# A change to a kernel

A Trainium2 kernel in raw Bass. Each change is traced through the code before it is run; then its result is given, and at the end why.

## The inputs

From the reference program:

~~~python
D_MODEL = 1024
BATCH = 1
SEQ = 512
DEPTH = 1
DEC_BATCH = 8
DEC_SEQ = 8
PAST_LEN = 256
PAGE_SIZE = 128
N_HEADS = 8
HEAD_DIM = 64
ATT_WIDTH = N_HEADS * HEAD_DIM
D_SSM = D_MODEL // 2
GROUP_CH = 16
N_GROUPS = D_SSM // GROUP_CH
SSM_STATE = 64
D_FF = 4 * D_MODEL
PLE_DIM = 256
Q_BLOCK = 128
RMS_EPS = 1e-6
DT_MIN = 1e-3
DT_MAX = 1e-1
SB_BIAS_INIT = -6.0
IN_WIDTH = 3 * ATT_WIDTH + D_SSM + 2 * D_MODEL
kernel_name = "hybrid_s5_stickbreaking_decoder_step"
~~~

The reference program's inputs, by name, type and shape:

~~~text
x_prompt: float32 [1, 512, 1024]
x_sample: float32 [8, 8, 1024]
p_prompt: float32 [1, 1, 512, 256]
p_sample: float32 [1, 8, 8, 256]
cache_k: float32 [1, 20, 128, 8, 64]
cache_v: float32 [1, 20, 128, 8, 64]
state_ssm: float32 [1, 8, 32, 64, 2]
page_table: int32 [8, 2]
g_mix: float32 [1, 1024]
w_in: float32 [1, 1024, 4096]
g_q: float32 [1, 64]
g_k: float32 [1, 64]
sb_bias: float32 [1, 8]
w_attn_out: float32 [1, 512, 1024]
ssm_a_re: float32 [1, 32, 64]
ssm_a_im: float32 [1, 32, 64]
ssm_log_dt: float32 [1, 32]
ssm_b_re: float32 [1, 32, 64, 16]
ssm_b_im: float32 [1, 32, 64, 16]
ssm_c_re: float32 [1, 32, 16, 64]
ssm_c_im: float32 [1, 32, 16, 64]
ssm_d: float32 [1, 512]
w_glu_val: float32 [1, 512, 1024]
w_glu_gate: float32 [1, 512, 1024]
w_out: float32 [1, 1024, 1024]
g_mlp: float32 [1, 1024]
w_up: float32 [1, 1024, 4096]
w_down: float32 [1, 4096, 1024]
g_ple: float32 [1, 1024]
w_ple: float32 [1, 256, 1024]
w_ple_gate: float32 [1, 1024, 1024]
~~~

## The kernel

This version passes the check below. Parts that the changes do not touch are left out, as marked.

~~~python
from contextlib import ExitStack
import numpy as np
import concourse.bass as bass
from concourse import mybir
ALU = mybir.AluOpType
ACT = mybir.ActivationFunctionType
F32 = mybir.dt.float32
F32R = mybir.dt.float32r
I32 = mybir.dt.int32
P = 128
D = 1024
KT = D // P
TP = 512
SB, ST = 8, 8
TS = SB * ST
T = TP + TS
HT = T // 2
H, HD = 8, 64
AW = H * HD
AT = AW // P
NPG, PG = 2, 128
DFF = 4096
PLE = 256
G, GC, NS = 32, 16, 64
GP = G // 2
CH = 8
NCH = T // CH
NPC = TP // CH
EPS = 1e-6
NPAGE, NVNEW = 10, 4
UW = 1024
NRAW, NSPLIT = 5, 3
TOK = [(128 * i, 128) for i in range(4)] + [(TP, TS)]
PI = float(np.pi)
# ... lines 35 to 37 left out
MAGIC = 12582912.0
ZOFF = {0: 0, 1: 512, 3: 896, 2: 1024}
ZW = 1280
SZW = 3 * 512
# ... lines 42 to 59 left out
DENSE = 4
LASTBANK = 6
def schedule_of(units):
    ev, jobs, uses = [], {}, [0] * 7
    n, dense = [0], [0]
    def job(name, place):
        jobs[name] = (place, uses[place])
        uses[place] += 1
    def dense_job(name):
        job(name, DENSE + dense[0] % 2)
        dense[0] += 1
    def event(*name, place=None):
        ev.append(name)
        if place is not None:
            job(name if len(name) > 1 else name[0], place)
    def unit(k=1):
        for _ in range(k):
            event("unit", n[0])
            for j in range(units[n[0]][3]):
                dense_job(("m", n[0], j))
            n[0] += 1
# ... lines 81 to 133 left out
    unit(4)
    for t in range(5):
        event("vout", t, place=t % 4)
    jobs["z_before"] = tuple(uses[:6])
    event("pairqk", 0)
    event("z", 0)
    event("z", 1)
    event("pairqk", 1)
    event("lsplit", 0)
    for h in range(H):
        if h % 2 == 0:
            event("pairv", h // 2)
        event("cum", h)
        if h < H - 1:
            event("lsplit", h + 1)
        event("wsplit", h)
        if h + 2 < H:
            event("z", h + 2)
            if h % 2 and h + 3 < H:
                event("pairqk", (h + 3) // 2)
        event("av", h, place=LASTBANK if h % 2 else 3)
    event("sz")
    for j in range(SB * NPG):
        event("skt", j)
        dense_job(("skt", j))
        if j == 7:
            unit()
    event("sl")
    unit(3)
    event("lsplit", H)
    event("scum")
    event("ysplit")
    unit()
    event("sav", place=3)
    event("merge")
# ... lines 169 to 209 left out
class Count:
    def __init__(self):
        self.made, self.waited, self.last = {}, {}, None
    def up(self, sem):
        self.made[sem] = self.made.get(sem, 0) + 1
        self.last = (sem, self.made[sem])
        return sem
    def upto(self, sem, count):
        self.last = (sem, count)
        return sem
    def next(self, sem):
        self.waited[sem] = self.waited.get(sem, 0) + 1
        return self.waited[sem]
def build(nc, i, o):
# ... lines 224 to 226 left out
    with ctx:
        def semaphore(name):
            return ctx.enter_context(nc.semaphore(name))
        def ring(name, slots):
            return [semaphore(f"{name}{slot}") for slot in range(slots)]
        ident_ready = semaphore("ident_ready")
        consts_ready = semaphore("consts_ready")
        gmix_in = semaphore("gmix_in")
        params_in = semaphore("params_in")
        sd_ready = semaphore("sd_ready")
        xn_ready = semaphore("xn_ready")
        h_hi = semaphore("h_hi")
        h_lo = semaphore("h_lo")
        w_hi = semaphore("w_hi")
        w_lo = semaphore("w_lo")
        act_hi = semaphore("act_hi")
        act_lo = semaphore("act_lo")
        sq_ready = semaphore("sq_ready")
        sq_used = semaphore("sq_used")
        nrm_ready = semaphore("nrm_ready")
        dt_ready = semaphore("dt_ready")
        theta_ready = semaphore("theta_ready")
        trig_ready = semaphore("trig_ready")
        s5_powers = semaphore("s5_powers")
        s5_bb = semaphore("s5_bb")
        ca_ready = semaphore("ca_ready")
        gnat_ready = semaphore("gnat_ready")
        vs_ready = semaphore("vs_ready")
        vs_spilled = semaphore("vs_spilled")
        t_in = semaphore("t_in")
        scanned = semaphore("scanned")
        fo_ready = semaphore("fo_ready")
        qk_hi = semaphore("qk_hi")
        qk_lo = semaphore("qk_lo")
        v_hi = semaphore("v_hi")
        v_lo = semaphore("v_lo")
        z_ready = semaphore("z_ready")
        z_abs = semaphore("z_abs")
        l_ready = semaphore("l_ready")
        L_raw = semaphore("L_raw")
        L_masked = semaphore("L_masked")
        L_hi = semaphore("L_hi")
        L_ready = semaphore("L_ready")
        cum_ready = semaphore("cum_ready")
        z_free = semaphore("z_free")
        w_masked = semaphore("w_masked")
        W_hi = semaphore("W_hi")
        w_ready = semaphore("w_ready")
        o_hi = semaphore("o_hi")
        table_in = semaphore("table_in")
        brow_in = semaphore("brow_in")
        qb_ready = semaphore("qb_ready")
        kt_used = semaphore("kt_used")
        vb_used = semaphore("vb_used")
        y_hi = semaphore("y_hi")
        y_lo = semaphore("y_lo")
        gl_sig = semaphore("gl_sig")
        mg_ready = semaphore("mg_ready")
        mg_hi = semaphore("mg_hi")
        mg_lo = semaphore("mg_lo")
        mg_done = semaphore("mg_done")
        xf_ready = semaphore("xf_ready")
        ms_sq = semaphore("ms_sq")
        ms_used = semaphore("ms_used")
        hs_ready = semaphore("hs_ready")
        hid_hi = semaphore("hid_hi")
        hid_lo = semaphore("hid_lo")
        pT_hi = semaphore("pT_hi")
        ysg_ready = semaphore("ysg_ready")
        yf_ready = semaphore("yf_ready")
        stored = semaphore("stored")
        act_steps = semaphore("act_steps")
        dve_steps = semaphore("dve_steps")
        pool_steps = semaphore("pool_steps")
# ... lines 301 to 311 left out
        def sb(name, shape, dt=F32):
            return ctx.enter_context(nc.sbuf_tensor(name, shape, dt))
# ... lines 314 to 323 left out
        bias = sb("bias", [P, H])
# ... lines 325 to 328 left out
        def placed(offset, name, shape, dt=F32):
            with ExitStack() as s:
                if offset:
                    s.enter_context(nc.sbuf_tensor(f"below_{name}", [P, offset // 4], F32))
                return s.enter_context(nc.sbuf_tensor(name, shape, dt))
        yact = placed(0, "yact", [P, AT, T])
        oT = [placed(9216 * (1 + n), f"oT{n}", [P, AT, T], F32R) for n in range(2)]
        qk = placed(27648, "qk", [P, 2, AT, T])
# ... lines 337 to 345 left out
        UT = placed(58880, "UT", [P, G, NCH])
# ... lines 347 to 349 left out
        CA = placed(77312, "CA", [P, 2, GP, CH + 1, GC])
        GT = placed(95744, "GT", [P, 2, GP, P])
        Tm = placed(95744, "Tm", [P, G, P])
        at = 112128
        def small(name, shape, dt=F32):
            nonlocal at
            t = placed(at, name, shape, dt)
            at += 4 * int(np.prod(shape[1:]))
            return t
# ... lines 359 to 381 left out
        khi, klo, qhi, qlo, vhi, vlo = pr
        Lsp, t1, t2 = [], [], []
# ... lines 384 to 392 left out
        pti = placed(122368, "pti", [1, SB * NPG], I32)
# ... lines 394 to 398 left out
        R = placed(0, "R", [P, KT, T])
# ... lines 400 to 413 left out
        banks = ctx.enter_context(nc.psum_tensor("banks", [P, 4, 512], F32))
        dense = ctx.enter_context(nc.psum_tensor("dense", [P, 2, 2, 512], F32))
        gates_d = nc.dram_tensor("gates_spill", [16, P, T], F32, kind="Internal").ap()
        vs_d = nc.dram_tensor("vs_spill", [GC, G, P], F32, kind="Internal").ap()
        def bank(job):
            if jobs[job][0] == LASTBANK:
                return dense[:, 1, 1, :]
            return banks[:, jobs[job][0], :]
        def dplace(job):
            return dense[:, jobs[job][0] - DENSE]
        def prod(job):
            return dplace(job)[:, :, 0:HT]
        def halves(ap):
            return ap.rearrange("p (a n) -> p a n", a=2)
        def f32(ap):
            return ap.bitcast(F32)
        def wsrc(u):
            kind, m, nk, nm = units[u]
            name, row, col = {
                "q": ("w_in", 0, 0), "k": ("w_in", 0, AW), "v": ("w_in", 0, 2 * AW), "u": ("w_in", 0, 3 * AW),
                "gate": ("w_in", 0, 4 * AW), "attn": ("w_attn_out", 0, 0), "val": ("w_glu_val", 0, 0),
                "glu": ("w_glu_gate", 0, 0), "out": ("w_out", 0, 0), "up": ("w_up", 0, 0),
                "down": ("w_down", 512 * (m // 8), 0), "ple": ("w_ple", 0, 0), "pgate": ("w_ple_gate", 0, 0)}[kind]
            col += 128 * (m % 8 if kind == "down" else m)
            w = i[name][0][row:row + 128 * nk, col:col + 128 * nm]
            return w.rearrange("(k p) m -> p k m", p=P)
        def wview(t, slot, u):
            return t[:, slot, :].rearrange("p (k m) -> p k m", k=units[u][2])
        def last_job(u):
            return ("m", u, units[u][3] - 1)
        FIRST = {}
        for n, u in enumerate(units):
            FIRST.setdefault(u[0], n)
        def full_of(job):
            return psum_full[jobs[job][0]]
        def free_of(job):
            return psum_free[jobs[job][0]]
        def full(job):
            return full_of(job), jobs[job][1] + 1
        def read(job):
            return free_of(job), jobs[job][1] + 1
        def used_before(job):
            return jobs[job][1] > 0
        def free(job):
            return free_of(job), jobs[job][1]
# ... lines 459 to 482 left out
            def weights(u):
                if u >= NRAW:
                    sync.wait_ge(w_lo, u - NRAW + 1)
                dst = wview(wraw, u % NRAW, u)
                sync.dma_start(dst, wsrc(u)).then_inc(raw_in[u % NRAW], 16)
            def tokens(t):
                t0, n = TOK[t]
                src = i["x_prompt"][0][t0:t0 + n, :] if t < 4 else i["x_sample"].rearrange("b s d -> (b s) d")
                sync.dma_start(xtok[0:n, t, :], src).then_inc(x_in[t], 16)
            def load_page(n):
                j, cache = n % (SB * NPG), i["cache_k" if n < SB * NPG else "cache_v"]
                page = sync.value_load(pti[0:1, j:j + 1], min_val=0, max_val=cache.shape[1] - 1)
                sync.dma_start(pages[:, n % NPAGE, :],
                               cache[0][bass.ds(page, 1)].rearrange("a r h d -> (a r) (h d)")).then_inc(page_in[n % NPAGE], 16)
# ... lines 497 to 514 left out
        N_PARAMS = 13 + 2 * 5
        @block.gpsimd
        def _(pool):
            count = Count()
            out_dmas = [0]
            def store(dst, src):
                pool.dma_start(dst, src).then_inc(stored, 16)
                out_dmas[0] += 1
            def tt(out, in0, in1, op):
                return nc.gpsimd.tensor_tensor(out=out, in0=in0, in1=in1, op=op)
# ... lines 525 to 557 left out
            def powers(lo, hi, n, part, step=1):
                v = pw_[:, part, lo:hi, :].rearrange("q k p -> q p k")
                if step < 0:
                    v = v[:, :, ::-1]
                return v.unsqueeze(3).to_broadcast([P, GP, n, GC])
            def gates_in(j):
                for slot in range(2):
                    pool.wait_ge(gate_out[slot], 16 * (j + 5))
                for which in range(2):
                    src = gates_d[8 * which + 2 * j:8 * which + 2 * j + 2].rearrange("m p t -> p m t")
                    pool.dma_start(gl[:, j % 2, which], src).then_inc(gl_in[j % 2], 16)
            def load_vnew(b):
                pool.dma_start(vnew[:, b % NVNEW, :], vtok[ST * b:ST * b + ST, 4, :]).then_inc(vnew_in[b % NVNEW], 16)
            def load_x2(t):
                t0, n = TOK[t]
                src = i["x_prompt"][0][t0:t0 + n, :] if t < 4 else i["x_sample"].rearrange("b s d -> (b s) d")
                pool.dma_start(xtok2[0:n, t % 2, :], src).then_inc(x2_in[t % 2], 16)
            def load_p(t):
                t0, n = TOK[t]
                src = i["p_prompt"][0, 0][t0:t0 + n, :] if t < 4 else i["p_sample"][0].rearrange("b s d -> (b s) d")
                pool.dma_start(ptok[0:n, t % 2, :], src).then_inc(p_in[t % 2], 16)
            for e in schedule:
                k, a = e[0], e[1:]
                if k == "s5big" and a[0] == 0:
# ... lines 582 to 588 left out
                    pool.wait_ge(*count.last)
                    tt(CA[:, 0], tm[0][:], tm[1][:], ALU.subtract).then_inc(count.up(pool_steps), 1)
                    pool.wait_ge(*count.last)
                    tt(tm[0][:], prr, ci, ALU.mult).then_inc(count.up(pool_steps), 1)
                    tt(tm[1][:], pri, cr, ALU.mult).then_inc(count.up(pool_steps), 1)
                    pool.wait_ge(*count.last)
                    tt(tm[0][:], tm[0][:], tm[1][:], ALU.add).then_inc(count.up(pool_steps), 1)
                    pool.wait_ge(*count.last)
                    nc.gpsimd.tensor_scalar(CA[:, 1], tm[0][:], -1.0, None, ALU.mult).then_inc(count.up(ca_ready), 1)
                    pool.wait_ge(*count.last)
                if k == "s5big":
# ... lines 600 to 612 left out
                    nc.gpsimd.tensor_tensor(out=gnat[:], in0=tm[0][:, :, 0:CH, :], in1=tm[1][:, :, 0:CH, :],
                                           op=ALU.subtract if part == 0 else ALU.add).then_inc(count.up(gnat_ready), 1)
                elif k == "vd":
                    pool.wait_ge(vs_ready, 1)
# ... lines 617 to 624 left out
                elif k == "tload":
                    for p in range(2):
                        for n in range(4):
                            pool.wait_ge(*full(("s", n, p)))
                    nc.gpsimd.memset(Tm[:], 0.0).then_inc(count.up(pool_steps), 1)
                    pool.wait_ge(*count.last)
                    pool.wait_ge(vs_spilled, 16)
                    for n in range(CH):
                        pool.dma_start(Tm[GC * n:GC * n + GC, :, GC * n:P],
                                      vs_d[:, :, 0:P - GC * n]).then_inc(t_in, 16)
                elif k == "pairqk" and a[0] == 0:
                    pool.dma_start(pti[:, :], i["page_table"].rearrange("b (n o) -> o (b n)", o=1)).then_inc(table_in, 16)
                elif k == "sfinal":
                    pool.wait_ge(*read("sfinal"))
                    store(o["ssm_sample"].rearrange("a b (p g) s i -> (a b p) (g s i)", g=2), sst[:, 0, :])
                    store(o["ssm_prompt"].rearrange("a b (p g) s i -> (a b p) (g s i)", g=2), sst[0:GP, 1, :])
                elif k == "vout":
                    t = a[0]
                    t0, n = TOK[t]
                    pool.wait_ge(*read(("vout", t)))
                    store(o["v_prompt"].rearrange("a b s h d -> (a b s) (h d)")[t0:t0 + n, :] if t < 4
                          else o["v_sample"].rearrange("a b s h d -> (a b s) (h d)"), vtok[0:n, t, :])
                elif k == "unit" and units[a[0]][0] == "gate":
                    m = units[a[0]][1]
                    pool.wait_ge(*read(("m", a[0], 0)))
                    pool.dma_start(gates_d[m], gst[:, m % 2, :]).then_inc(gate_out[m % 2], 16)
                elif k == "z":
                    pool.wait_ge(L_raw, a[0] + 1)
                    for b in range(4):
                        v = t2[a[0] % 2][:, ZOFF[b]:ZOFF[b] + P]
                        nc.gpsimd.affine_select(out=v, in_=v, compare_op=ALU.is_gt, fill=0.0, base=0,
                                                pattern=[[1, P]], channel_multiplier=-1).then_inc(count.up(L_masked), 1)
                elif k == "cum":
# ... lines 658 to 661 left out
                                                pattern=[[1, P]], channel_multiplier=-1).then_inc(count.up(w_masked), 1)
                elif k == "sz":
                    pool.dma_start(sbr[:, :], i["sb_bias"]).then_inc(brow_in, 16)
                    pool.wait_ge(*full(("av", H - 1)))
                    for b in range(NVNEW):
                        load_vnew(b)
                elif k == "sl":
                    pool.wait_ge(L_raw, H + 1)
                    v = t2[0][0:ST, 1024:SZW].rearrange("p (c t) -> p c t", t=ST)
                    nc.gpsimd.affine_select(out=v, in_=v, compare_op=ALU.is_gt, fill=0.0, base=0,
                                            pattern=[[0, 64], [1, ST]], channel_multiplier=-1).then_inc(count.up(L_masked), 1)
                elif k == "scum":
                    pool.wait_ge(z_free, H + 1)
# ... lines 675 to 712 left out
            pool.wait_ge(stored, 16 * out_dmas[0])
        def piece_list(h):
            return [(P, 0, ZW)] if h < H else [(P, 0, 1024), (ST, 1024, SZW)]
        def zflat(h, rows, c0, c1):
            if h % 2:
                return dense[0:rows, :, :, :].rearrange("p a b c -> p (a b c)")[:, c0:c1]
            return banks[0:rows, 0:3, :].rearrange("p b c -> p (b c)")[:, c0:c1]
        def sample_out(h2):
            v = bank("sav").rearrange("q (b p h t) -> q h p b t", b=SB, p=AT, h=2)
            return v[64 * h2:64 * h2 + 64, h2]
        def sample_cols(t, h2):
            return t[64 * h2:64 * h2 + 64, :, TP:T].rearrange("q p (b t) -> q p b t", t=ST)
        @block.scalar
        def _(scalar):
            count = Count()
            def split(u):
                if u >= len(units):
                    return
                scalar.wait_ge(raw_in[u % NRAW], 16 * (u // NRAW + 1))
                if u >= NSPLIT:
                    scalar.wait_ge(*full(last_job(u - NSPLIT)))
                nc.scalar.copy(whi[:, u % NSPLIT, :], wraw[:, u % NRAW, :]).then_inc(count.up(w_hi), 1)
            def feed(m, w):
                scalar.wait_ge(xf_ready, count.next(xf_ready))
                nc.scalar.copy(act[0][:, m, :], xf[:, m % 2, :]).then_inc(count.up(act_hi), 1)
                if m >= 2:
                    scalar.wait_ge(ms_used, (KT - 1) * (w - 1) + m - 1)
                elif w == 2:
                    scalar.wait_ge(*full(("ms", 0, "b")))
                nc.scalar.activation(sq[:, m % 2, :], R[:, m, :], ACT.Square).then_inc(count.up(ms_sq), 1)
# ... lines 743 to 799 left out
            for e in schedule:
# ... lines 801 to 822 left out
                elif k == "s5small":
# ... lines 824 to 829 left out
                    scalar.wait_ge(*count.last)
                    nc.scalar.activation(ta[3][:], ta[0][:], ACT.Sin, scale=-1.0, bias=halfpi[:, :]).then_inc(
                        count.up(trig_ready), 1)
                elif k == "unit":
                    unit_out(a[0])
                    split(a[0] + NSPLIT)
                elif k == "qkrstd":
                    for half in range(2):
                        scalar.wait_ge(*full(f"qs{half}"))
                        nc.scalar.activation(nrm[:, HT * half:HT * half + HT], banks[0:16, half, 0:HT], ACT.Sqrt,
                                                 scale=1.0 / HD, bias=eps[0:16, :]).then_inc(count.upto(*read(f"qs{half}")), 1)
                elif k in ("kout", "vout"):
                    t = a[0]
# ... lines 843 to 847 left out
                    dst = kst[0:n, t % 2, :] if k == "kout" else vtok[0:n, t, :]
                    nc.scalar.copy(dst, bank(e)[0:n, :]).then_inc(count.upto(*read(e)), 1)
                elif k == "ut":
                    q, half = a
# ... lines 852 to 870 left out
                elif k == "yt":
                    q, half = a
                    scalar.wait_ge(*full(e))
                    dst = yact[:, q, :].rearrange("p (n j) -> p j n", j=CH)[:, 4 * half:4 * half + 4, :]
                    nc.scalar.activation(dst, bank(e)[:, 0:4 * NCH].rearrange("p (j n) -> p j n", j=4),
                                             ACT.Gelu_apprx_tanh).then_inc(count.upto(*read(e)), 1)
                elif k == "pairqk":
                    p = a[0]
                    if p:
                        scalar.wait_ge(z_ready, 2 * p)
                    else:
                        scalar.wait_ge(*read(("vout", 3)))
                        scalar.wait_ge(*read(("vout", 4)))
                    nc.scalar.copy(khi[:], qk[:, 1, p, 0:TP]).then_inc(count.up(qk_hi), 1)
                    nc.scalar.copy(qhi[:], qk[:, 0, p, 0:TP]).then_inc(count.up(qk_hi), 1)
                elif k == "pairv":
                    p = a[0]
                    if p:
                        scalar.wait_ge(*full(("av", 2 * p - 1)))
                    nc.scalar.copy(vhi[:].rearrange("s (b c) -> s b c", b=4),
                                   vtok[:, 0:4, P * p:P * p + P]).then_inc(count.up(v_hi), 1)
                elif k in ("z", "sl"):
                    h = a[0] if k == "z" else H
                    t = t1[h % 2]
                    scalar.wait_ge(z_abs, h + 1)
                    for rows, c0, c1 in piece_list(h):
                        nc.scalar.activation(t[0:rows, c0:c1], t[0:rows, c0:c1], ACT.Exp).then_inc(
                            count.up(act_steps), 1)
                    scalar.wait_ge(*count.last)
                    for rows, c0, c1 in piece_list(h):
                        nc.scalar.activation(t[0:rows, c0:c1], t[0:rows, c0:c1], ACT.Ln, bias=1.0).then_inc(
                            count.up(l_ready if c1 > 1024 else act_steps), 1)
                elif k == "lsplit":
                    h = a[0]
                    scalar.wait_ge(L_masked, 4 * h + 4 if h < H else 4 * H + 1)
                    if h >= 2:
                        scalar.wait_ge(*full(("av", h - 2)))
                    for rows, c0, c1 in piece_list(h):
                        nc.scalar.copy(Lsp[h % 2][0][0:rows, c0:c1], t2[h % 2][0:rows, c0:c1]).then_inc(
                            count.up(L_hi if c1 > 1024 else act_steps), 1)
                elif k in ("cum", "scum"):
# ... lines 912 to 914 left out
                    for rows, c0, c1 in piece_list(h):
                        nc.scalar.activation(t1[h % 2][0:rows, c0:c1], zflat(h, rows, c0, c1), ACT.Exp, **kw).then_inc(
                            count.up(z_free if c1 > 1024 else act_steps), 1)
                elif k == "wsplit":
                    h = a[0]
                    scalar.wait_ge(w_masked, 4 * h + 4)
                    nc.scalar.copy(Lsp[h % 2][0][:, 0:ZW], t1[h % 2][:, 0:ZW]).then_inc(count.up(W_hi), 1)
                elif k == "av":
                    h = a[0]
                    r = 64 * (h % 2)
                    scalar.wait_ge(*full(e))
                    nc.scalar.copy(oT[0][r:r + 64, h // 2, 0:TP], bank(e)[r:r + 64, :]).then_inc(count.up(o_hi), 1)
                elif k == "skt":
                    j = a[0]
                    scalar.wait_ge(*full(e))
                    if j > 1:
                        scalar.wait_ge(kt_used, j - 1)
                    nc.scalar.copy(KTb[:, j % 2, :], dplace(e)[:, 0, :]).then_inc(count.upto(*read(e)), 1)
                elif k == "sav":
                    scalar.wait_ge(*full("sav"))
                    for h2 in range(2):
                        nc.scalar.copy(sample_cols(oT[0], h2), sample_out(h2)).then_inc(count.up(o_hi), 1)
                elif k == "ysplit":
                    nc.scalar.copy(yh[0][:], yact[:]).then_inc(count.up(y_hi), 1)
                elif k == "xT":
                    t, half = a
# ... lines 941 to 944 left out
                elif k == "msinv" and a[0] == 1:
                    for half, ab in enumerate("ab"):
                        scalar.wait_ge(*full(("ms", 1, ab)))
                        nc.scalar.activation(inv[:, HT * half:HT * half + HT], banks[:, half, 0:HT], ACT.Sqrt,
                                                 scale=1.0 / D, bias=eps[:, :]).then_inc(count.upto(*read(("ms", 1, ab))), 1)
                elif k == "pT":
                    t = a[0]
                    t0, n = TOK[t]
                    scalar.wait_ge(*full(e))
                    nc.scalar.copy(pT[0][:, :, t0:t0 + n], bank(e)[:, 0:2 * P].rearrange("p (k n) -> p k n", k=2)[:, :, 0:n]).then_inc(count.up(pT_hi), 1)
                elif k == "yout":
                    m = a[0]
                    scalar.wait_ge(*full(("yout", m, "a")))
                    nc.scalar.copy(ytok[:, 0:4, P * m:P * m + P], banks[:, 2, :].rearrange("p (t c) -> p t c", t=4)).then_inc(count.upto(*read(("yout", m, "a"))), 1)
                    scalar.wait_ge(*full(("yout", m, "b")))
                    nc.scalar.copy(ytok[0:TS, 4, P * m:P * m + P], banks[0:TS, 3, 0:P]).then_inc(count.upto(*read(("yout", m, "b"))), 1)
        @block.vector
        def _(vector):
            count = Count()
            def tt(out, in0, in1, op):
                return nc.vector.tensor_tensor(out=out, in0=in0, in1=in1, op=op)
            def cmul(out_re, out_im, a_re, a_im, b_re, b_im, s1, s2):
                tt(out=s1, in0=a_re, in1=b_re, op=ALU.mult).then_inc(count.up(dve_steps), 1)
                tt(out=s2, in0=a_im, in1=b_im, op=ALU.mult).then_inc(count.up(dve_steps), 1)
                vector.wait_ge(*count.last)
                tt(out=out_re, in0=s1, in1=s2, op=ALU.subtract).then_inc(count.up(dve_steps), 1)
                vector.wait_ge(*count.last)
                tt(out=s1, in0=a_re, in1=b_im, op=ALU.mult).then_inc(count.up(dve_steps), 1)
                tt(out=s2, in0=a_im, in1=b_re, op=ALU.mult).then_inc(count.up(dve_steps), 1)
                vector.wait_ge(*count.last)
                tt(out=out_im, in0=s1, in1=s2, op=ALU.add).then_inc(count.up(dve_steps), 1)
                vector.wait_ge(*count.last)
            def lower(lo, whole, hi):
                return nc.vector.tensor_tensor(out=lo, in0=whole, in1=f32(hi), op=ALU.subtract)
            def split(u):
                if u < len(units):
                    vector.wait_ge(w_hi, u + 1)
                    lower(wlo[:, u % NSPLIT, :], wraw[:, u % NRAW, :], whi[:, u % NSPLIT, :]).then_inc(
                        count.up(w_lo), 1)
            def feed(m, w):
                vector.wait_ge(*count.last)
                nc.vector.tensor_scalar(xf[:, m % 2, :], R[:, m, :], gains[:, w, m:m + 1], None, ALU.mult).then_inc(count.up(xf_ready), 1)
                vector.wait_ge(act_hi, KT * (w - 1) + m + 1)
                lower(act[1][:, m, :], xf[:, m % 2, :], act[0][:, m, :]).then_inc(count.up(act_lo), 1)
# ... lines 989 to 1054 left out
            for e in schedule:
# ... lines 1056 to 1168 left out
                elif k == "vd":
                    tt(dti[:], ident[0:GC, 0:GC].unsqueeze(1).to_broadcast([GC, G, GC]),
                       dd[:].unsqueeze(2).to_broadcast([GC, G, GC]), ALU.mult).then_inc(count.up(dve_steps), 1)
                    vector.wait_ge(*count.last)
                    tt(vs[:, :, 0:GC], vs[:, :, 0:GC], dti[:], ALU.add).then_inc(count.up(vs_ready), 1)
                elif k == "ug":
                    q, half = a
# ... lines 1176 to 1188 left out
                elif k == "scan":
# ... lines 1190 to 1198 left out
                    dst = Hb[:, :, :, 1 + d:NPC]
                    tt(dst, dst, sc[0][:, :, :, 0:n], ALU.add).then_inc(count.up(dve_steps), 1)
                    vector.wait_ge(*count.last)
                    tt(dst[:, 0], dst[:, 0], sc[1][:, 1, :, 0:n], ALU.subtract).then_inc(count.up(dve_steps), 1)
                    tt(dst[:, 1], dst[:, 1], sc[1][:, 0, :, 0:n], ALU.add).then_inc(count.up(scanned), 1)
                elif k == "sfinal":
                    vector.wait_ge(*count.last)
# ... lines 1206 to 1209 left out
                    vector.wait_ge(*count.last)
                    tt(Fh[:], Fh[:], t9[0][:], ALU.add).then_inc(count.up(dve_steps), 1)
                    vector.wait_ge(*count.last)
                    tt(Fh[:, 0], Fh[:, 0], t9[1][:, 1], ALU.subtract).then_inc(count.up(dve_steps), 1)
                    tt(Fh[:, 1], Fh[:, 1], t9[1][:, 0], ALU.add).then_inc(count.up(dve_steps), 1)
                    vector.wait_ge(*count.last)
                    nc.vector.tensor_copy(Fo[:].rearrange("q i (n p) -> q i p n", p=GP), Fh[:]).then_inc(count.up(fo_ready), 1)
                elif k == "pairqk":
                    p = a[0]
                    vector.wait_ge(qk_hi, 2 * p + 2)
                    lower(klo[:], qk[:, 1, p, 0:TP], khi[:]).then_inc(count.up(qk_lo), 1)
                    lower(qlo[:], qk[:, 0, p, 0:TP], qhi[:]).then_inc(count.up(qk_lo), 1)
                elif k == "pairv":
                    p = a[0]
                    vector.wait_ge(v_hi, p + 1)
                    vv = [x[:].rearrange("s (b c) -> s b c", b=4) for x in (vlo, vhi)]
                    lower(vv[0], vtok[:, 0:4, P * p:P * p + P], vv[1]).then_inc(count.up(v_lo), 1)
                elif k in ("z", "sl"):
                    h = a[0] if k == "z" else H
                    ta_, tb = t1[h % 2], t2[h % 2]
                    vector.wait_ge(*((z_ready, h + 1) if h < H else (kt_used, SB * NPG)))
                    if h >= 2:
                        vector.wait_ge(w_ready, h - 1)
                    for rows, c0, c1 in piece_list(h):
                        b = bias[0:rows, h:h + 1] if h < H else 0.0
                        nc.vector.tensor_scalar(tb[0:rows, c0:c1], zflat(h, rows, c0, c1), b, None,
                                                ALU.add).then_inc(count.up(dve_steps), 1)
                    vector.wait_ge(*count.last)
                    for rows, c0, c1 in piece_list(h):
                        z = tb[0:rows, c0:c1]
                        nc.vector.scalar_tensor_tensor(out=ta_[0:rows, c0:c1], in0=z, scalar=-1.0, in1=z,
                                                       op0=ALU.mult, op1=ALU.min).then_inc(
                            count.up(z_abs if c1 > 1024 else dve_steps), 1)
                    vector.wait_ge(l_ready, h + 1)
                    for rows, c0, c1 in piece_list(h):
                        nc.vector.scalar_tensor_tensor(out=tb[0:rows, c0:c1], in0=tb[0:rows, c0:c1], scalar=0.0,
                                                       in1=ta_[0:rows, c0:c1], op0=ALU.max, op1=ALU.add).then_inc(
                            count.up(L_raw if c1 > 1024 else dve_steps), 1)
                elif k == "lsplit":
                    h = a[0]
                    hi, lo = Lsp[h % 2]
                    vector.wait_ge(L_hi, h + 1)
                    for rows, c0, c1 in piece_list(h):
                        lower(lo[0:rows, c0:c1], t2[h % 2][0:rows, c0:c1], hi[0:rows, c0:c1]).then_inc(
                            count.up(L_ready if c1 > 1024 else dve_steps), 1)
                elif k == "wsplit":
                    h = a[0]
                    hi, lo = Lsp[h % 2]
                    vector.wait_ge(W_hi, h + 1)
                    lower(lo[:, 0:ZW], t1[h % 2][:, 0:ZW], hi[:, 0:ZW]).then_inc(count.up(w_ready), 1)
                elif k == "av":
                    h = a[0]
                    r = 64 * (h % 2)
                    if h == 0:
                        vector.wait_ge(stored, 16 * 7)
                    vector.wait_ge(o_hi, count.next(o_hi))
                    lower(oT[1][r:r + 64, h // 2, 0:TP], bank(e)[r:r + 64, :], oT[0][r:r + 64, h // 2, 0:TP]).then_inc(
                        count.upto(*read(e)), 1)
                elif k == "sz":
                    vector.wait_ge(brow_in, 16)
                    nc.vector.tensor_copy(brow[:].rearrange("o (b h t) -> o b h t", b=SB, h=H),
                                         sbr[:].unsqueeze(1).unsqueeze(3).to_broadcast([1, SB, H, ST])).then_inc(count.up(dve_steps), 1)
                    nc.vector.memset(Qb[:], 0.0).then_inc(count.up(dve_steps), 1)
                    vector.wait_ge(*count.last)
                    for h2 in range(2):
                        nc.vector.tensor_copy(Qb[64 * h2:64 * h2 + 64, :, :, 8 * h2:8 * h2 + 8],
                                             qk[64 * h2:64 * h2 + 64, 0, :, TP:T].rearrange("q p (b t) -> q b p t", t=ST)).then_inc(count.up(qb_ready), 1)
                elif k == "sav":
                    for h2 in range(2):
                        vector.wait_ge(o_hi, count.next(o_hi))
                        lower(sample_cols(oT[1], h2), sample_out(h2), sample_cols(oT[0], h2)).then_inc(
                            count.upto(*read("sav")) if h2 else count.up(dve_steps), 1)
                elif k == "ysplit":
                    vector.wait_ge(y_hi, count.next(y_hi))
                    lower(yh[1][:], yact[:], yh[0][:]).then_inc(count.up(y_lo), 1)
                elif k == "msinv":
                    w = a[0]
                    if w == 0:
                        for half, ab in enumerate("ab"):
                            vector.wait_ge(*full(("ms", 0, ab)))
                            nc.vector.tensor_scalar(inv[:, HT * half:HT * half + HT], banks[:, half, 0:HT], 1.0 / D, EPS,
                                                       ALU.mult, ALU.add).then_inc(count.upto(*read(("ms", 0, ab))), 1)
                        vector.wait_ge(*count.last)
                    else:
# ... lines 1294 to 1306 left out
            def mm(out, lhsT, rhs, start=False, stop=False):
                return nc.tensor.matmul(out, lhsT, rhs, start=start, stop=stop, skip_group_check=True)
            def three(out, w, x, start=False, stop=False):
                mm(out, w[0], x[0], start=start)
                mm(out, w[0], x[1])
                return mm(out, w[1], x[0], stop=stop)
# ... lines 1313 to 1325 left out
            def unit(u):
                kind, m0, nk, nm = units[u]
                tensor.wait_ge(w_lo, u + 1)
                x = operand(u)
                if u == 0:
                    tensor.wait_ge(h_lo, 10)
                if u == FIRST["attn"]:
                    tensor.wait_ge(*read("sav"))
                if u == FIRST["val"]:
                    tensor.wait_ge(y_lo, 1)
                if u == FIRST["ple"]:
                    tensor.wait_ge(*read(("pT", 4)))
                wh, wl = [wview(w, u % NSPLIT, u) for w in (whi, wlo)]
                for j in range(nm):
                    job = ("m", u, j)
                    if used_before(job):
                        tensor.wait_ge(*free(job))
                    out = dplace(job)
                    c = slice(P * j, P * j + P)
                    for k in range(nk):
                        if u == FIRST["out"]:
                            tensor.wait_ge(mg_lo, k + 1)
                        if u == FIRST["up"]:
                            tensor.wait_ge(act_lo, k + 1)
                        if u == FIRST["pgate"]:
                            tensor.wait_ge(act_lo, KT + k + 1)
                        if kind == "down" and j == 0 and m0 % 8 == 0:
                            tensor.wait_ge(hid_lo, 4 * (m0 // 8) + k + 1)
                        for w, xx, first, last in ((wh, x[0], k == 0, False), (wh, x[1], False, False),
                                                   (wl, x[0], False, k == nk - 1)):
                            for half in range(2):
                                ins = mm(out[:, half, 0:HT], w[:, k, c], xx[:, k, HT * half:HT * half + HT],
                                         start=first, stop=last)
                    ins.then_inc(full_of(job), 1)
            def transpose(out, in_, rows=P):
                return nc.tensor.transpose(out, in_, ident[0:rows, 0:rows])
            def page_scores(j):
                b, page = j // NPG, j % NPG
                tensor.wait_ge(*read(("skt", j)))
                for p in range(AT):
                    c = 16 * (AT * b + p)
                    ins = mm(banks[:, page, c:c + 16], KTb[:, j % 2, P * p:P * p + P], Qb[:, b, p, :], stop=True)
                ins.then_inc(kt_used, 1)
# ... lines 1369 to 1560 left out
                    tensor.wait_ge(*read(("av", H - 1)))
# ... lines 1562 to 1660 left out
INS = ["x_prompt", "x_sample", "p_prompt", "p_sample", "cache_k", "cache_v", "state_ssm", "page_table",
# ... lines 1662 to 1664 left out
OUTS = [("y_prompt", (1, TP, D)), ("y_sample", (SB, ST, D)), ("k_prompt", (1, 1, TP, H, HD)),
        ("v_prompt", (1, 1, TP, H, HD)), ("ssm_prompt", (1, 1, G, NS, 2)), ("k_sample", (1, SB, ST, H, HD)),
        ("v_sample", (1, SB, ST, H, HD)), ("ssm_sample", (1, SB, G, NS, 2))]
def kernel(**inputs):
# ... lines 1669 to 1672 left out
    for name in INS:
        a = np.ascontiguousarray(inputs[name])
        arrays[f"in_{name}"] = a
        i[name] = nc.dram_tensor(f"in_{name}", a.shape, mybir.dt.from_np(a.dtype), kind="ExternalInput").ap()
    for name, shape in OUTS:
        o[name] = nc.dram_tensor(f"out_{name}", shape, F32, kind="ExternalOutput").ap()
# ... lines 1679 to 1682 left out
~~~

## The check

Each version is built for the chip and then run in the instruction-level simulator with its race detector on. The run must end, and the outputs must be finite and agree with the reference within bounds. A version can fail by a data race, a semaphore race, a deadlock, NaN or inf, wrong values, a read of memory that it has not written, or a refusal by the build. The simulator fills memory that was never written with NaN and refuses most reads of bytes that still belong to an earlier tile.

## Change 1, to the kernel above

~~~diff
--- before.py
+++ after.py
@@ -137,21 +137,28 @@
     jobs["z_before"] = tuple(uses[:6])
     event("pairqk", 0)
     event("z", 0)
+    event("zln", 0)
     event("z", 1)
     event("pairqk", 1)
     event("lsplit", 0)
+    event("zln", 1)
     for h in range(H):
         if h % 2 == 0:
             event("pairv", h // 2)
         event("cum", h)
         if h < H - 1:
             event("lsplit", h + 1)
-        event("wsplit", h)
         if h + 2 < H:
             event("z", h + 2)
             if h % 2 and h + 3 < H:
                 event("pairqk", (h + 3) // 2)
+        event("wsplit", h)
+        if h:
+            event("oout", h - 1)
+        if h + 2 < H:
+            event("zln", h + 2)
         event("av", h, place=LASTBANK if h % 2 else 3)
+    event("oout", H - 1)
     event("sz")
     for j in range(SB * NPG):
         event("skt", j)
@@ -159,6 +166,7 @@
         if j == 7:
             unit()
     event("sl")
+    event("zln", H)
     unit(3)
     event("lsplit", H)
     event("scum")
@@ -261,6 +269,7 @@
         v_hi = semaphore("v_hi")
         v_lo = semaphore("v_lo")
         z_ready = semaphore("z_ready")
+        z_copied = semaphore("z_copied")
         z_abs = semaphore("z_abs")
         l_ready = semaphore("l_ready")
         L_raw = semaphore("L_raw")
@@ -632,8 +641,20 @@
                     for n in range(CH):
                         pool.dma_start(Tm[GC * n:GC * n + GC, :, GC * n:P],
                                       vs_d[:, :, 0:P - GC * n]).then_inc(t_in, 16)
-                elif k == "pairqk" and a[0] == 0:
-                    pool.dma_start(pti[:, :], i["page_table"].rearrange("b (n o) -> o (b n)", o=1)).then_inc(table_in, 16)
+                elif k == "pairqk":
+                    p = a[0]
+                    if p:
+                        pool.wait_ge(z_ready, 2 * p)
+                    else:
+                        pool.wait_ge(*read(("vout", 3)))
+                        pool.wait_ge(*read(("vout", 4)))
+                    nc.gpsimd.tensor_copy(khi[:], qk[:, 1, p, 0:TP]).then_inc(count.up(qk_hi), 1)
+                    nc.gpsimd.tensor_copy(qhi[:], qk[:, 0, p, 0:TP]).then_inc(count.up(qk_hi), 1)
+                    pool.wait_ge(*count.last)
+                    tt(klo[:], qk[:, 1, p, 0:TP], f32(khi[:]), ALU.subtract).then_inc(count.up(qk_lo), 1)
+                    tt(qlo[:], qk[:, 0, p, 0:TP], f32(qhi[:]), ALU.subtract).then_inc(count.up(qk_lo), 1)
+                    if p == 0:
+                        pool.dma_start(pti[:, :], i["page_table"].rearrange("b (n o) -> o (b n)", o=1)).then_inc(table_in, 16)
                 elif k == "sfinal":
                     pool.wait_ge(*read("sfinal"))
                     store(o["ssm_sample"].rearrange("a b (p g) s i -> (a b p) (g s i)", g=2), sst[:, 0, :])
@@ -648,7 +669,7 @@
                     m = units[a[0]][1]
                     pool.wait_ge(*read(("m", a[0], 0)))
                     pool.dma_start(gates_d[m], gst[:, m % 2, :]).then_inc(gate_out[m % 2], 16)
-                elif k == "z":
+                elif k == "zln" and a[0] < H:
                     pool.wait_ge(L_raw, a[0] + 1)
                     for b in range(4):
                         v = t2[a[0] % 2][:, ZOFF[b]:ZOFF[b] + P]
@@ -665,7 +686,7 @@
                     pool.wait_ge(*full(("av", H - 1)))
                     for b in range(NVNEW):
                         load_vnew(b)
-                elif k == "sl":
+                elif k == "zln":
                     pool.wait_ge(L_raw, H + 1)
                     v = t2[0][0:ST, 1024:SZW].rearrange("p (c t) -> p c t", t=ST)
                     nc.gpsimd.affine_select(out=v, in_=v, compare_op=ALU.is_gt, fill=0.0, base=0,
@@ -874,23 +895,16 @@
                     dst = yact[:, q, :].rearrange("p (n j) -> p j n", j=CH)[:, 4 * half:4 * half + 4, :]
                     nc.scalar.activation(dst, bank(e)[:, 0:4 * NCH].rearrange("p (j n) -> p j n", j=4),
                                              ACT.Gelu_apprx_tanh).then_inc(count.upto(*read(e)), 1)
-                elif k == "pairqk":
-                    p = a[0]
-                    if p:
-                        scalar.wait_ge(z_ready, 2 * p)
-                    else:
-                        scalar.wait_ge(*read(("vout", 3)))
-                        scalar.wait_ge(*read(("vout", 4)))
-                    nc.scalar.copy(khi[:], qk[:, 1, p, 0:TP]).then_inc(count.up(qk_hi), 1)
-                    nc.scalar.copy(qhi[:], qk[:, 0, p, 0:TP]).then_inc(count.up(qk_hi), 1)
+                elif k == "pairqk" and a[0] == 0:
+                    nc.scalar.preload_act_table_set("natural_log_exp_and_others")
                 elif k == "pairv":
                     p = a[0]
                     if p:
                         scalar.wait_ge(*full(("av", 2 * p - 1)))
                     nc.scalar.copy(vhi[:].rearrange("s (b c) -> s b c", b=4),
                                    vtok[:, 0:4, P * p:P * p + P]).then_inc(count.up(v_hi), 1)
-                elif k in ("z", "sl"):
-                    h = a[0] if k == "z" else H
+                elif k == "zln":
+                    h = a[0]
                     t = t1[h % 2]
                     scalar.wait_ge(z_abs, h + 1)
                     for rows, c0, c1 in piece_list(h):
@@ -919,11 +933,11 @@
                     h = a[0]
                     scalar.wait_ge(w_masked, 4 * h + 4)
                     nc.scalar.copy(Lsp[h % 2][0][:, 0:ZW], t1[h % 2][:, 0:ZW]).then_inc(count.up(W_hi), 1)
-                elif k == "av":
+                elif k == "oout":
                     h = a[0]
                     r = 64 * (h % 2)
-                    scalar.wait_ge(*full(e))
-                    nc.scalar.copy(oT[0][r:r + 64, h // 2, 0:TP], bank(e)[r:r + 64, :]).then_inc(count.up(o_hi), 1)
+                    scalar.wait_ge(*full(("av", h)))
+                    nc.scalar.copy(oT[0][r:r + 64, h // 2, 0:TP], bank(("av", h))[r:r + 64, :]).then_inc(count.up(o_hi), 1)
                 elif k == "skt":
                     j = a[0]
                     scalar.wait_ge(*full(e))
@@ -1214,11 +1228,6 @@
                     tt(Fh[:, 1], Fh[:, 1], t9[1][:, 0], ALU.add).then_inc(count.up(dve_steps), 1)
                     vector.wait_ge(*count.last)
                     nc.vector.tensor_copy(Fo[:].rearrange("q i (n p) -> q i p n", p=GP), Fh[:]).then_inc(count.up(fo_ready), 1)
-                elif k == "pairqk":
-                    p = a[0]
-                    vector.wait_ge(qk_hi, 2 * p + 2)
-                    lower(klo[:], qk[:, 1, p, 0:TP], khi[:]).then_inc(count.up(qk_lo), 1)
-                    lower(qlo[:], qk[:, 0, p, 0:TP], qhi[:]).then_inc(count.up(qk_lo), 1)
                 elif k == "pairv":
                     p = a[0]
                     vector.wait_ge(v_hi, p + 1)
@@ -1226,15 +1235,17 @@
                     lower(vv[0], vtok[:, 0:4, P * p:P * p + P], vv[1]).then_inc(count.up(v_lo), 1)
                 elif k in ("z", "sl"):
                     h = a[0] if k == "z" else H
+                    vector.wait_ge(*((z_ready, h + 1) if h < H else (kt_used, SB * NPG)))
+                    for rows, c0, c1 in piece_list(h):
+                        b = bias[0:rows, h:h + 1] if h < H else 0.0
+                        nc.vector.tensor_scalar(t2[h % 2][0:rows, c0:c1], zflat(h, rows, c0, c1), b, None,
+                                                ALU.add).then_inc(count.up(z_copied if c1 > 1024 else dve_steps), 1)
+                elif k == "zln":
+                    h = a[0]
                     ta_, tb = t1[h % 2], t2[h % 2]
-                    vector.wait_ge(*((z_ready, h + 1) if h < H else (kt_used, SB * NPG)))
                     if h >= 2:
                         vector.wait_ge(w_ready, h - 1)
-                    for rows, c0, c1 in piece_list(h):
-                        b = bias[0:rows, h:h + 1] if h < H else 0.0
-                        nc.vector.tensor_scalar(tb[0:rows, c0:c1], zflat(h, rows, c0, c1), b, None,
-                                                ALU.add).then_inc(count.up(dve_steps), 1)
-                    vector.wait_ge(*count.last)
+                    vector.wait_ge(z_copied, h + 1)
                     for rows, c0, c1 in piece_list(h):
                         z = tb[0:rows, c0:c1]
                         nc.vector.scalar_tensor_tensor(out=ta_[0:rows, c0:c1], in0=z, scalar=-1.0, in1=z,
@@ -1257,14 +1268,14 @@
                     hi, lo = Lsp[h % 2]
                     vector.wait_ge(W_hi, h + 1)
                     lower(lo[:, 0:ZW], t1[h % 2][:, 0:ZW], hi[:, 0:ZW]).then_inc(count.up(w_ready), 1)
-                elif k == "av":
+                elif k == "oout":
                     h = a[0]
                     r = 64 * (h % 2)
                     if h == 0:
                         vector.wait_ge(stored, 16 * 7)
                     vector.wait_ge(o_hi, count.next(o_hi))
-                    lower(oT[1][r:r + 64, h // 2, 0:TP], bank(e)[r:r + 64, :], oT[0][r:r + 64, h // 2, 0:TP]).then_inc(
-                        count.upto(*read(e)), 1)
+                    lower(oT[1][r:r + 64, h // 2, 0:TP], bank(("av", h))[r:r + 64, :],
+                          oT[0][r:r + 64, h // 2, 0:TP]).then_inc(count.upto(*read(("av", h))), 1)
                 elif k == "sz":
                     vector.wait_ge(brow_in, 16)
                     nc.vector.tensor_copy(brow[:].rearrange("o (b h t) -> o b h t", b=SB, h=H),
~~~

### Trace

1. The diff, in order.
 - schedule_of: new events `zln` and `oout`. `z h+2` now precedes `wsplit h`, and `oout h-1` and `zln h+2` follow it. `oout H-1` precedes `sz`, and `zln H` follows `sl`.
 - One new semaphore, `z_copied`.
 - GpSimd `pairqk`: writes khi, qhi, klo, qlo and raises qk_hi and qk_lo; the pti DMA comes after it.
 - GpSimd masks of t2 move from `z`/`sl` to `zln`.
 - ScalarE: `pairqk` becomes one table preload; Exp/Ln on t1 move to `zln`; the oT[0] copy moves to `oout`.
 - VectorE: `pairqk` is removed; `z`/`sl` only copies zflat into t2; `zln` does the rest; the oT[1] subtraction moves to `oout`.

2. Dispatch. Does every event reach one branch? On GpSimd `elif k == "zln" and a[0] < H` comes before `elif k == "zln"`, so h = 8 takes the second, which waits `L_raw, H + 1` = 9. ScalarE and VectorE each handle all nine. `bank(("av", h))` uses the key that `event("av", h, place=...)` stores. The branches for other engines are partly left out.

3. Does VectorE's early write of t2 overrun readers? At h = 0, `z 2` writes t2[0], last used by head 0. Its readers after VectorE's zln are ScalarE's lsplit copy, VectorE's `lower`, and the GpSimd mask that writes it. VectorE waited `L_hi, 1` in lsplit 0, and ScalarE had waited `L_masked, 4` before that copy. The `lower` read signals L_ready, on which the cum matmuls depend (the tensor wait is left out). It is also an earlier VectorE instruction over the same bytes, and one more wait, `z_ready, 3`, stands between. A middle trip, `z 5` in iteration 3: lsplit 3 came in iteration 2, with `L_hi, 4` waited. Last, `sl` writes t2[0] after head 6, whose lsplit waited `L_hi, 7`. The old `w_ready` wait guarded t1, which W occupies, not t2; it now stands in `zln`, where t1 is written. Closed by `vector.wait_ge(L_hi, h + 1)` with the z_ready wait (kt_used before `sl`).

4. Does zln see the copied t2? For h < 8, piece_list gives one piece ending at 1280, so it raises z_copied once, and `vector.wait_ge(z_copied, h + 1)` counts 1 to 8. For h = 8 the piece ending at 1024 raises dve_steps and the one ending at 1536 raises z_copied to 9. The second increment stands for both, since the Trainium skill gives VectorE a strict FIFO queue, and the second copy comes behind the first. The unchanged `z_abs` and `L_raw` signals use the same last-piece form. All increments come from VectorE, so no other increment can meet the wait.

5. t1. zln h+2 overwrites t1[h%2], which held W of head h. Its readers are ScalarE's wsplit copy and VectorE's `lower`; `w_ready, h + 1` follows `W_hi, h + 1`, which follows the GpSimd masks through `w_masked, 4h + 4`. For h+2 = 2 the wait is w_ready 1, raised by wsplit 0, which precedes zln 2 on VectorE. For zln 8 it is 7, raised by wsplit 6. No self-wait.

6. Deadlock through the new order. VectorE in iteration h now waits `z_ready, h + 3` before it does wsplit h. TensorE's order in the schedule is cum h, z h+2, av h; z h+2 reuses the banks of head h, freed by ScalarE's exp in cum h, which comes before ScalarE's wsplit. ScalarE's exp needs only cum h, and that needs L_ready from lsplit h. So z h+2 does not need w_ready h+1; av h does, later. The tensor z code is left out. ScalarE: cum h, lsplit h+1 (L_masked from zln h+1, iteration h-1; `full(("av", h-1))`, iteration h-1), wsplit h, oout h-1, zln h+2. VectorE has the same order without cum h and with z h+2 inserted. At the start: z 0, zln 0, z 1, pairqk 1, lsplit 0, zln 1; GpSimd masks head 0 before its wait `z_ready, 2`, so lsplit 0 has its mask. No cycle in the printed lines.

7. GpSimd pairqk. For p = 1 it waits z_ready 2, so z 0 and z 1 have finished reading khi to qlo. In iteration h = 3, p = 3 waits z_ready 6, raised by z 5 just before. Next, cross-core reads: the Trainium skill warns that consecutive Pool instructions are no barrier between Q7 cores. Here `pool.wait_ge(*count.last)` waits qk_hi 2p+2, needing both copies. The subtractions read the same partitions anyway. qk_lo can reach 2p+2 only after both are done; the tensor wait value is left out.

8. Are the operands legal? qk and the pr tiles are indexed as SBUF operands with P partitions and 512 columns; no PSUM is touched, so the rule that GpSimd cannot access PSUM holds. The `lower` form on VectorE used the same f32 view. The line declaring `pr` is left out; the bitcast shows the hi tiles are of another type than F32. The Trainium skill does not say how GpSimd writes a float32r output, so the rounding remains a residual risk, not a finding.

9. First pair's inputs. GpSimd waits read(vout 3) and read(vout 4), the waits ScalarE had. The qk writers are partly left out. VectorE no longer waits qk_hi, but its first `z` waits z_ready 1, which should come through the pair's qk_lo and so through these waits. ScalarE's vtok reads in pairv 0 follow zln 0 and its `z_abs, 1`, the same chain. The pti DMA moves later in the same queue; `table_in` still announces it, and no wait printed before it needs it.

10. Deferred oout and PSUM. av 0 is in bank 3, av 1 in dense[:, 1, 1], and av 2 needs read(av 0). oout 0 is in iteration 1, before av 2 in iteration 2. Last, oout 6 is in iteration 7 and oout 7 after the loop; sav in bank 3 follows read(av 6). Does av's bank meet zflat? Odd z uses columns 0 to 1279 of dense, ending in dense[:, 1, 0]; even z uses banks 0 to 2. Separate banks. Later units' dense jobs could reuse dense[:, 1, 1], but the printed `tensor.wait_ge(*read(("av", H - 1)))` stands for that, and both halves of oout 7 precede `sz` on their engines. Its place in the tensor stream is left out.

11. oT. `o_hi` is waited through count.next, eight oouts and then two sav copies, in the same order on both engines. `stored, 16 * 7` counts two sfinal stores and five vout stores, all issued by GpSimd before pairqk 0. Closed. attn waits read(sav), which VectorE raises after every oout.

12. preload_act_table_set. The named set holds exp and ln, and the Trainium skill says copy is in every set, so nothing on ScalarE in this stretch leaves it. Whether the builder offers the call under this name is not shown.

13. Weighing. No printed line leaves an access unordered or a wait unmet. The riskiest new access is VectorE's copy into t2[h%2] ahead of wsplit; `vector.wait_ge(L_hi, h + 1)` with the z_ready wait closes it. The remaining doubt lies in GpSimd's float32r writes and unseen aliases. The forecast is that the version passes.

Verdict before the run: it passes the check (chance of passing: 82 in 100).

### Result

The version passed the check.

## Why change 1 passed

A near version deadlocked:

~~~text
DeadlockException: Deadlock detected!
simulate(): machine quiescent with 25 timeline(s) still parked — deadlock:
  core 0 I-1417: parked on SemWait { wait: SyncWait { sync_type: semaphore, id: 132, ant_name: Some("z_abs"), wait_mode: sem_ge_imm, wait_value: Some(3), wait_reg: None }, receive_overhead_ns: 8 }
  core 0 I-141: parked on SemWait { wait: SyncWait { sync_type: semaphore, id: 209, ant_name: Some("psum_full6"), wait_mode: sem_ge_imm, wait_value: Some(4), wait_reg: None }, receive_overhead_ns: 0 }
[cut]
~~~

From that version to this one:

~~~diff
--- before.py
+++ after.py
@@ -270,4 +270,5 @@
         v_lo = semaphore("v_lo")
         z_ready = semaphore("z_ready")
+        z_copied = semaphore("z_copied")
         z_abs = semaphore("z_abs")
         l_ready = semaphore("l_ready")
@@ -1235,13 +1236,15 @@
                 elif k in ("z", "sl"):
                     h = a[0] if k == "z" else H
+                    vector.wait_ge(*((z_ready, h + 1) if h < H else (kt_used, SB * NPG)))
+                    for rows, c0, c1 in piece_list(h):
+                        b = bias[0:rows, h:h + 1] if h < H else 0.0
+                        nc.vector.tensor_scalar(t2[h % 2][0:rows, c0:c1], zflat(h, rows, c0, c1), b, None,
+                                                ALU.add).then_inc(count.up(z_copied if c1 > 1024 else dve_steps), 1)
+                elif k == "zln":
+                    h = a[0]
                     ta_, tb = t1[h % 2], t2[h % 2]
-                    vector.wait_ge(*((z_ready, h + 1) if h < H else (kt_used, SB * NPG)))
                     if h >= 2:
                         vector.wait_ge(w_ready, h - 1)
-                    for rows, c0, c1 in piece_list(h):
-                        b = bias[0:rows, h:h + 1] if h < H else 0.0
-                        nc.vector.tensor_scalar(tb[0:rows, c0:c1], zflat(h, rows, c0, c1), b, None,
-                                                ALU.add).then_inc(count.up(dve_steps), 1)
-                    vector.wait_ge(*count.last)
+                    vector.wait_ge(z_copied, h + 1)
                     for rows, c0, c1 in piece_list(h):
                         z = tb[0:rows, c0:c1]
@@ -1249,7 +1252,4 @@
                                                        op0=ALU.mult, op1=ALU.min).then_inc(
                             count.up(z_abs if c1 > 1024 else dve_steps), 1)
-                elif k == "zln":
-                    h = a[0]
-                    ta_, tb = t1[h % 2], t2[h % 2]
                     vector.wait_ge(l_ready, h + 1)
                     for rows, c0, c1 in piece_list(h):
~~~

The easiest place to break was the wait `vector.wait_ge(w_ready, h - 1)`. The schedule now puts `z h+2` before `wsplit h`, and VectorE raises w_ready itself, in wsplit. In the near version that wait still stood in the `z` branch. At `z 2` in iteration 0 it asked for w_ready 1, which only VectorE's later wsplit 0 gives.

VectorE would park there with z_abs raised twice, by z 0 and z 1. The message fits: an instruction waits for `z_abs` value 3, likely ScalarE's `scalar.wait_ge(z_abs, h + 1)` in zln 2. VectorE's own line is cut, so the w_ready wait is read from the code. The psum_full6 wait of 4 fits a wait for the last av, on a queue whose lines are not printed; it is an outcome of the same stop.

This version leaves only the z_ready wait and the copy into t2 in `z`. The w_ready wait moved to `zln`, after wsplit h, where t1 is overwritten. The copy needs no w_ready, since W lies in t1; t2's last reader on ScalarE finished by `vector.wait_ge(L_hi, h + 1)`. `vector.wait_ge(z_copied, h + 1)` orders the copy before the later reads. In the kernel before the change, wsplit h came before z h+2, so the same wait was met. The rule, that a queue cannot wait on its own later instruction, comes from the code's order and the message.

The trace in hindsight. Step 5 decided it: for zln 2 the wait is w_ready 1, raised by wsplit 0 ahead of it; for zln 8 it is 7, raised by wsplit 6. Step 3 showed why t2 may be written earlier, and step 6 traced the queues. Step 13 ranks the t2 copy as riskiest, while the near version broke at the w_ready wait that step 5 closed.

Steps 6, 7 and 10 rest partly on left-out tensor lines, step 9 on left-out qk writers, and step 8 on the left-out `pr` declaration. The pass settles, for the simulator, the doubts over the preload call and GpSimd's float32r writes; the chip was not run.

To carry over. When a schedule change moves an event ahead of another on the same engine, check each wait in the moved branch against increments that engine itself makes later; here the part that needed w_ready had to be split off and left behind wsplit.
